# A change to a kernel

A Trainium2 kernel in raw Bass. Each change is traced through the code before it is run; then its result is given, and at the end why.

## The inputs

From the reference program:

~~~python
D_MODEL = 1024
BATCH = 1
SEQ = 128
DEPTH = 4
DEC_BATCH = 1
DEC_SEQ = 128
PAST_LEN = 128
GRID_W = 64
N_MIXERS = 3
N_DN = (DEPTH + 2) // 3
N_SC = (DEPTH + 1) // 3
N_NA = DEPTH // 3
N_DENSE = (DEPTH + 1) // 2
N_MOE = DEPTH // 2
DN_DK = 128
DN_DV = 128
DN_HEADS = D_MODEL // DN_DK
DN_CONV = 3
DN_CHUNK = 64
SC_CONV = 3
NA_HD = 64
NA_HEADS = D_MODEL // NA_HD
WIN_H = 8
WIN_W = 16
NA_QB = WIN_W
NA_KB = 2 * WIN_W
D_FF = 2816
N_EXPERTS = 8
TOP_K = 2
D_FF_EXPERT = 1408
EPS = 1e-6
NEG_INF = -1e30
kernel_name = "hybrid_diffusion_trunk_step"
~~~

The reference program's inputs, by name, type and shape:

~~~text
x_prompt: float32 [1, 128, 1024]
x_sample: float32 [1, 128, 1024]
state_dn: float32 [1, 2, 2, 8, 128, 128]
cache_na_k: float32 [1, 1, 16, 128, 64]
cache_na_v: float32 [1, 1, 16, 128, 64]
c: float32 [1, 1024]
c_ctx: float32 [1024]
ada_w: float32 [4, 1024, 6144]
ada_b: float32 [4, 6144]
norm_mix: float32 [4, 1024]
norm_ffn: float32 [4, 1024]
dn_w_in: float32 [2, 1024, 4096]
dn_w_ab: float32 [2, 1024, 32]
dn_conv: float32 [2, 3, 3072]
dn_a_log: float32 [2, 2, 8]
dn_dt_bias: float32 [2, 2, 8]
dn_norm: float32 [2, 128]
dn_w_out: float32 [2, 1024, 1024]
sc_w_in: float32 [1, 1024, 3072]
sc_conv: float32 [1, 3, 1024]
sc_w_out: float32 [1, 1024, 1024]
na_w_qkv: float32 [1, 1024, 3072]
na_q_norm: float32 [1, 64]
na_k_norm: float32 [1, 64]
na_rpb: float32 [1, 16, 15, 31]
na_w_out: float32 [1, 1024, 1024]
ff_w_gu: float32 [2, 1024, 5632]
ff_w_down: float32 [2, 2816, 1024]
moe_router: float32 [2, 1024, 8]
moe_w_gu: float32 [2, 8, 1024, 2816]
moe_w_down: float32 [2, 8, 1408, 1024]
~~~

## The kernel

This version passes the check below. Parts that the changes do not touch are left out, as marked.

~~~python
from contextlib import ExitStack
import numpy as np
import concourse.bass as bass
from concourse import mybir
ALU = mybir.AluOpType
ACT = mybir.ActivationFunctionType
AX = mybir.AxisListType
F32 = mybir.dt.float32
P = 128
DM = 1024
KC = DM // P
T = 128
NT = 2 * T
DEPTH = 4
# ... lines 15 to 17 left out
DFF, DFE, NE, TOP_K = 2816, 1408, 8, 2
# ... lines 19 to 22 left out
SLOTS = 11
SLOT = 3072
# ... lines 25 to 30 stand in the diff
C_CAP = C_RK + NE * NE
NCONST = C_CAP + 2 * P
# ... lines 33 to 77 left out
        self.first, self.slot, self.before, self.arrived = [], [], [], []
        self.scratch, self.scratch_before, self.moe_slot, self.moe_before = {}, {}, {}, {}
        self.ada = {}
        holder, landed, ptr, held, k = [None] * SLOTS, [0] * SLOTS, 0, [], 0
# ... lines 82 to 118 left out
PLAN = Plan()
DN_LAYERS = [l for l in range(DEPTH) if KIND[l] == "dn"]
def trunk(nc, a, outs):
    y_p, y_s, new_dn, new_k, new_v = outs
    with ExitStack() as ctx:
        def sb(name, shape):
            return ctx.enter_context(nc.sbuf_tensor(name, shape, F32))
        def sem(name):
            return ctx.enter_context(nc.semaphore(name))
        ring = sb("ring", [P, SLOTS, SLOT])
        xT = sb("xT", [P, KC, NT])
        hT = sb("hT", [P, KC, NT])
        cst = sb("cst", [P, NCONST])
        par = sb("par", [P, 8, P])
        mods = sb("mods", [P, DEPTH, 6 * KC, 2])
# ... lines 134 to 145 stand in the diff
        tri = [cst[:, C_TF:C_TF + P], cst[:, C_TB:C_TB + P]]
        blk64 = cst[:, C_BLK:C_BLK + P]
        identc = cst[:, C_IDC:C_IDC + HB]
# ... lines 149 to 151 left out
        def wk(off, *dims):
            n = int(np.prod(dims))
            assert off + n <= 10240
            v = work[:, off:off + n]
            if len(dims) == 1:
                return v
            names = "abcd"[:len(dims)]
            return v.rearrange("p (%s) -> p %s" % (" ".join(names), " ".join(names)),
                               **dict(zip(names, dims)))
# ... lines 161 to 171 left out
        xtok = wk(0, 2, DM)
        prow = wk(2048, 9, P)
        gate_s = wk(W1, 3, NT)
# ... lines 175 to 189 stand in the diff
        sc_y = wk(W3, 2, 2, NT)
        qT, kT, zT = wk(W1, KC, NT), wk(W2, KC, NT), wk(W3, KC, NT)
        vtok = wk(W4, H, 2, P)
# ... lines 193 to 202 left out
        kv_out, y_out = sem("kv_out"), sem("y_out")
        unit_done = sem("unit_done")
        p_pro, p_ss, p_gu, p_ab, p_at = (sem("p_" + n) for n in ("pro", "ss", "gu", "ab", "at"))
# ... lines 206 to 210 left out
        d_chain, d_pro, d_x, d_h, d_prod, d_act, d_mix, d_conv, d_l2, d_vt, d_kt, d_ct = (
            sem("d_" + n) for n in ("chain", "pro", "x", "h", "prod", "act", "mix", "conv", "l2",
                                    "vt", "kt", "ct"))
        d_gate, d_fin, d_nx = sem("d_gate"), sem("d_fin"), sem("d_nx")
        d_dec, d_qd, d_m, d_r0, d_v = (sem("d_" + n) for n in ("dec", "qd", "m", "r0", "v"))
        d_loc, d_max, d_p, d_pt = (sem("d_" + n) for n in ("loc", "max", "p", "pt"))
        a_chain, a_pro, a_sq, a_rs, a_h, a_pj, a_sl, a_silu, a_l2sq, a_l2n, a_l2r, a_gate = (
# ... lines 218 to 229 stand in the diff
        SL0 = {0: 0, 3: 12}
        L20 = {0: 0, 2: 12, 3: 20}
        VT0, KT0 = {0: 0, 2: 4, 3: 8}, {0: 0, 2: 2, 3: 4}
        MIX0 = {0: 0, 1: 4, 3: 8}
# ... lines 234 to 239 stand in the diff
        def nth(hd, k, per):
            return 2 * per * (hd // 2) + 2 * k + hd % 2 + 1
        def spread(pairs, x, n):
            at = n * pairs + x
# ... lines 244 to 246 left out
        def sv(i, *dims):
            n = int(np.prod(dims))
            v = sm[:, i, 0:n]
            if len(dims) == 1:
                return v
            names = "abcd"[:len(dims)]
            return v.rearrange("p (%s) -> p %s" % (" ".join(names), " ".join(names)),
                               **dict(zip(names, dims)))
        DTB, EXPA, U_, BCP, MAX0, AU, EX, LN1, EB, G_, B1, BETA, GC, TG, EG, KD, NEG_EG, BKD = range(18)
        LG, CMB, MX4, GQ, SEL, MX = range(18, 24)
# ... lines 257 to 267 left out
        def ROWS512(l, core=False):
# ... lines 269 to 279 left out
        def pair(t, w):
            return t[:, 2 * w:2 * w + 2, :].rearrange("p c n -> p (c n)")
        block = ctx.enter_context(nc.Block())
        @block.sync
        def _(sp):
# ... lines 285 to 287 left out
            done = [0]
            def slot_free(n):
                if PLAN.before[n] is None:
                    return
# ... lines 292 to 298 stand in the diff
                    sp.wait_ge(a_mix, KC)
                    sp.wait_ge(kv_out, 32)
                else:
                    sp.wait_ge(d_mix, 4 if m == 0 else 12)
                    for out in state_out:
                        sp.wait_ge(out, 64 if m == 0 else 128)
            def panel(n, w, n0, width):
                slot_free(n)
                dst = ring[:, PLAN.slot[n], 0:KC * width].rearrange("p (k n) -> p k n", k=KC)
# ... lines 308 to 315 left out
            def ffn_unit(s, landed, gate, up, down):
                g = ring[:, s, 0:KC * P].rearrange("p (k n) -> p k n", k=KC)
                v = ring[:, s, KC * P:2 * KC * P].rearrange("p (k n) -> p k n", k=KC)
                sp.dma_start(g, gate).then_inc(landed, 16)
                sp.dma_start(v, up).then_inc(landed, 16)
                sp.dma_start(ring[:, s, 2 * KC * P:SLOT], down).then_inc(landed, 16)
            for l in range(DEPTH):
# ... lines 323 to 335 left out
                def dense(it, j):
                    gu, dn = a["ff_w_gu"][l // 2], a["ff_w_down"][l // 2]
                    c = it * DFE + j * P
                    ffn_unit(PLAN.slot[n0 + j], slot_in[PLAN.slot[n0 + j]],
# ... lines 340 to 352 stand in the diff
                        dense(0, j)
                    with sp.Fori(1, DFF // DFE) as it:
                        for j in range(SLOTS):
                            sp.wait_ge(unit_done, it * SLOTS + (n0 + j - SLOTS + 1))
                            dense(it, j)
                else:
                    for j in range(SLOTS):
                        if PLAN.moe_before[l][j]:
# ... lines 361 to 371 stand in the diff
            sp.wait_ge(d_fin, 4)
            sp.dma_start(y_s[0], xtok[:, 1, :]).then_inc(y_out, 16)
            sp.wait_ge(y_out, 32)
        @block.gpsimd
        def _(po):
# ... lines 377 to 397 left out
            def dn_states(l):
# ... lines 399 to 401 left out
                for d in range(2):
                    po.dma_start(S0(l)[:, d], a["state_dn"][0, j, d].rearrange("h k v -> k h v")) \
                        .then_inc(s0_in, 16)
                for h in range(H):
                    po.wait_ge(a_o, H * i + h + 1)
# ... lines 407 to 412 stand in the diff
                po.dma_start(rpb_sb[3 * h:3 * h + 3, 48:79], a["na_rpb"][0, h, WIN_H - 2:WIN_H + 1, :]) \
                    .then_inc(rpb_in, 16)
            po.wait_ge(rpb_in, 16 * NH)
            po.dma_start(rpad.rearrange("r (c u) -> r c u", u=127),
# ... lines 417 to 422 stand in the diff
            for r in range(2):
                for r2 in range(2):
                    src = bass.AP(rpad.tensor, (r2 - r + 1) * GRID_W * 127 + 63,
# ... lines 426 to 434 left out
            po.wait_ge(d_kt, KT0[2] + 2)
            po.dma_start(new_k[0, 0].rearrange("h t d -> t h d"),
                         ktok_na.rearrange("p (h d) -> p h d", h=NH)).then_inc(kv_out, 16)
            po.wait_ge(kv_out, 32)
# ... lines 439 to 444 stand in the diff
        def _(pe):
            def mm(out, lhsT, rhs, start=True, stop=True, **kw):
                return pe.matmul(out, lhsT, rhs, start=start, stop=stop, **kw)
# ... lines 448 to 587 left out
                    def f(h, p, hd, X, Y, Z):
                        pe.wait_ge(a_ut, nth(hd, lev - 1, LEV))
                        for c, r in blocks():
                            ins = mm(ps[r, X, HB * c:HB * c + HB], AT(l, p)[r, c, r], UT(l, p)[r, 0, c, :])
                        ins.then_inc(p_w, 1)
                    return f
                def s_ut(lev):
                    def f(h, p, hd, X, Y, Z):
                        pe.wait_ge(d_m, nth(hd, lev - 1, LEV - 1))
                        last = lev == LEV - 1
                        if not last:
                            for c, r in blocks():
                                mm(utps(Y, 0, c, r), UT(l, p)[r, 1, c, :], MW(l, p)[r, c, :], False, False,
                                   skip_group_check=True)
                        for c, r in blocks():
                            ins = mm(utps(Y, 1, c, r), MW(l, p)[r, c, :], UT(l, p)[r, 1, c, :], False, last,
                                     skip_group_check=True)
                        ins.then_inc(p_ut, 1)
# ... lines 606 to 744 left out
            def experts(l):
# ... lines 746 to 764 left out
                mm(ps[:, 3, 16:24], ones, sel[:, 0, :], True, False)
# ... lines 766 to 862 stand in the diff
                def gate_up(it, j, first):
                    n = n0 + j
                    pe.wait_ge(slot_in[PLAN.slot[n]], it * 48 + PLAN.arrived[n])
# ... lines 866 to 876 left out
                def down(it, j, start=False, stop=False):
                    pe.wait_ge(d_act, it * SLOTS + (c0 + j + 1))
                    w = ring[:, PLAN.slot[n0 + j], 2 * KC * P:SLOT]
                    for k in range(KC):
                        ins = mm(ps[:, 2 + k // 2, (k % 2) * NT:(k % 2 + 1) * NT], w[:, k * P:(k + 1) * P],
                                 act_s[:, j % 3, :], start and k % 2 == 0, stop, skip_group_check=True)
                    return ins.then_inc(unit_done, 1)
# ... lines 884 to 917 left out
        def _(act):
            chained = [0]
            def link(ins):
                chained[0] += 1
                ins.then_inc(a_chain, 1)
                act.wait_ge(a_chain, chained[0])
            def f(out, in_, fn, **kw):
                return act.activation(out, in_, fn, **kw)
# ... lines 926 to 1075 left out
            done = [0]
            def experts(l):
                i, q0 = l // 2, done[0]
                act.wait_ge(moe["d_lg"], i + 1)
                f(sv(CMB, 16), sv(CMB, 16), ACT.Exp).then_inc(moe["a_lg"], 1)
# ... lines 1081 to 1125 stand in the diff
                    act.wait_ge(p_gu, it * SLOTS + (c0 + j + 1))
                    if not first or j >= 3:
                        act.wait_ge(d_act, it * SLOTS + (c0 + j - last_in(j) + 1))
                    f(gate_s[:, j % 3, :], ps[:, FB[j % 3], 0:NT], ACT.Silu).then_inc(a_silu, 1)
# ... lines 1130 to 1140 left out
        def _(dve):
            chained = [0]
            def link(ins):
                chained[0] += 1
                ins.then_inc(d_chain, 1)
                dve.wait_ge(d_chain, chained[0])
# ... lines 1147 to 1273 left out
                def col(k, d, g, h):
                    n = (2 * d + g) * H + h
                    return sv(k, 32)[:, n:n + 1]
# ... lines 1277 to 1310 left out
                    def f(h, p, hd, X, Y, Z):
                        dve.wait_ge(p_w, nth(hd, lev - 1, LEV - 1))
                        tt(four(MW(l, p)), ps[:, X, 0:4 * HB].rearrange("p (d g n) -> p d g n", d=2, g=2), level(lev),
                           ALU.mult).then_inc(d_m, 1)
# ... lines 1315 to 1418 left out
            def routing(l):
# ... lines 1420 to 1428 left out
                lower = cst[:, C_RK:C_RK + 64].rearrange("p (e f) -> p e f", e=NE)
# ... lines 1430 to 1433 left out
                sel, mx = sv(SEL, 16), sv(MX, 4)
                dve.tensor_reduce(sel, rk[:, 0].rearrange("p g e f -> p (g e) f"), AX.X, ALU.add)
                link(dve.tensor_reduce(mx[:, 0:2], lg, AX.X, ALU.max))
                ts(sel, sel, float(TOP_K), None, ALU.is_lt).then_inc(moe["d_sel"], 1)
                dve.wait_ge(moe["d_sel"], i + 1)
                tt(e, lg, mx[:, 0:2, None].to_broadcast([P, 2, NE]), ALU.subtract).then_inc(moe["d_lg"], 1)
                dve.wait_ge(moe["a_lg"], i + 1)
# ... lines 1441 to 1464 stand in the diff
                def col(t, g, q):
                    return t[:, g, q:q + 1] if isinstance(q, int) else t[:, g, bass.ds(q, 1)]
                def chosen(q, r, first):
# ... lines 1468 to 1531 stand in the diff
                    dve.wait_ge(a_silu, it * SLOTS + (c0 + j + 1))
                    if not first or j >= 3:
                        dve.wait_ge(unit_done, it * SLOTS + (PLAN.first[l]["ffn"] + j - last_in(j) + 1))
# ... lines 1535 to 1575 left out
~~~

## The check

Each version is built for the chip and then run in the instruction-level simulator with its race detector on. The run must end, and the outputs must be finite and agree with the reference within bounds. A version can fail by a data race, a semaphore race, a deadlock, NaN or inf, wrong values, a read of memory that it has not written, or a refusal by the build. The simulator fills memory that was never written with NaN and refuses most reads of bytes that still belong to an earlier tile. The race detector takes semaphore waits and drains, with what follows from them, as order. Queue order serves between TensorE's matmuls and transposes, except in the row-tile case below; on another engine it does not order a compute instruction's write after an earlier compute instruction's read, whatever the distance. It also counts as data races, when nothing orders them, two engines on one PSUM bank and 32-partition quadrant, reads included; two matmuls from different row tiles of one tiling mode into one bank and quadrant; and two Pool instructions in which different Q7 cores both read or both write the same 16 partitions, the cores being counted from each operand's start partition. A wait on an engine's compute instruction covers its earlier compute instructions. Most reads of SBUF or PSUM bytes last written under another tensor's name are refused, padding included.

## Change 1, to the kernel above

~~~diff
--- before.py
+++ after.py
@@ -25,6 +25,10 @@
 SCR = 3
 LEV = 6
 HB = 64
+CAP, BLK, GW, DW = 96, 32, 384, 256
+STEPS, QUARTER = 3, 256
+EXTRA = 5
+COLS = NE + EXTRA + 1
 KIND = ["dn", "sc", "na", "dn"]
 C_ID, C_ONE, C_TF, C_TB, C_BLK, C_NAM, C_IDC, C_LEV = 0, 128, 256, 384, 512, 640, 768, 832
 C_RK = C_LEV + LEV * 2 * HB
@@ -134,12 +138,14 @@
         gscs = sb("gscs", [P, DEPTH, 2, KC, 2])
         csil = sb("csil", [P, 2, KC])
         eps = sb("eps", [P, 1])
+        tick = sb("tick", [P, 1])
         work = sb("work", [P, 10240])
         wab = sb("wab", [P, KC, 32])
         rout = sb("rout", [P, KC, NE])
         arow = sb("arow", [P, 32])
         sm = sb("sm", [P, 24, 32])
         ps = ctx.enter_context(nc.psum_tensor("ps", [P, 8, 512], F32))
+        y_rows = nc.dram_tensor("y_rows", ((NE + EXTRA) * CAP, DM), F32, kind="Internal").ap()
         rpad = nc.dram_tensor("rpb_rows", (NH * 3, GRID_W * 127), F32, kind="Internal").ap()
         ident = cst[:, C_ID:C_ID + P]
         ones = cst[:, C_ONE:C_ONE + P]
@@ -175,15 +181,22 @@
         act_s = wk(W1 + 768, 3, NT)
         rstd = wk(W1 + 1536, NT)
         h_tok = wk(0, 2, DM)
-        xg = wk(2048, KC, P)
-        y_sum = wk(3072, KC, NT)
-        y_e = wk(5120, DM)
-        G_sel, G_cmb = wk(6144, 2, P), wk(6400, 2, P)
-        S_cmb = wk(6656, NT)
-        mg_s, ma_s, ma_T = wk(6912, 2, P), wk(7168, 2, P), wk(7424, 2, P)
+        xg = wk(2048, KC, CAP)
+        ma_s, ma_T, mg_s = wk(2816, STEPS, GW), wk(3968, STEPS, GW), wk(5120, GW)
+        y_e = wk(5504, STEPS, QUARTER)
+        G_sel = wk(6272, 2, CAP)
+        y_hi, y_lo, y_tok = wk(0, 2, DM), wk(2048, 2, DM), wk(4096, 2, DM)
         iota = wk(7680, P)
-        slotv, combv = wk(7808, 2, 2 * NE + 1), wk(7842, 2, 2 * NE + 1)
-        rk = wk(7876, 2, 2, NE * NE).rearrange("p a b (e f) -> p a b e f", e=NE)
+        rk = wk(6464, 2, 2, NE * NE).rearrange("p a b (e f) -> p a b e f", e=NE)
+        slotv, combv, cand = wk(7808, 2, COLS), wk(7836, 2, COLS), wk(7864, 2, 2 * NE)
+        over = wk(7896, 2 * NE)
+        place, before_e = wk(7912, 2 * NE), wk(6720, 2, NE * NE).rearrange("p a (e f) -> p a e f", e=NE)
+        pick, picked = wk(7928, EXTRA, 2 * NE), wk(6848, 2, EXTRA * 2 * NE)
+        col_v, col_w = wk(8008, 2, COLS), wk(8036, 2, COLS)
+        hi_lo, w_hi_lo = wk(8064, 2, 2), wk(8068, 2, 2)
+        experts_f = wk(8072, COLS)
+        rows_at = wk(8086, 2, 2).bitcast(mybir.dt.uint32)
+        order_e = wk(8090, COLS).bitcast(mybir.dt.int32)
         rounds = wk(8132, 1).bitcast(mybir.dt.int32)
         sc_b, sc_c = wk(W1, 2, 2, NT), wk(W1 + 1024, 2, 2, NT)
         sc_cu = wk(W2, 2, 2, 2, 130)
@@ -218,12 +231,12 @@
             sem("a_" + n) for n in ("chain", "pro", "sq", "rs", "h", "pj", "sl", "silu", "l2sq", "l2n", "l2r", "gate"))
         a_dec, a_qe, a_ut, a_y, a_z, a_o = (sem("a_" + n) for n in ("dec", "qe", "ut", "y", "z", "o"))
         a_cp, a_exp, a_pt, a_mix = (sem("a_" + n) for n in ("cp", "exp", "pt", "mix"))
-        o_z = sem("o_z")
+        o_z, filled = sem("o_z"), sem("filled")
         moe_in = [sem(f"moe_in{x}") for x in range(SLOTS)]
         moe = {n: sem(f"m_{n}") for n in
-             ("p_gu", "p_tr", "p_down", "p_sc", "p_st", "p_ga", "p_ht", "p_rt",
-              "a_silu", "a_at", "a_y", "a_s", "a_xg", "a_ht", "a_lg",
-              "d_act", "d_y", "d_sc", "d_gc", "d_g", "d_xg", "d_ht", "d_sel", "d_np", "d_lg")}
+             ("p_gu", "p_tr", "p_dn", "p_ga", "p_ht", "p_rt", "p_yt",
+              "a_silu", "a_at", "a_y", "a_xg", "a_ht", "a_lg", "a_hi",
+              "d_act", "d_y", "d_g", "d_xg", "d_ht", "d_sel", "d_np", "d_lg", "d_idx", "d_yt", "y_out", "o_all", "y_in0", "y_in1")}
         ctx.enter_context(nc.allow_non_contiguous_dma("weight panels and small parameters"))
         PE_STEPS, AT_STEP = 16, [0, 1, 3, 5, 7, 9, 11, 14]
         PJ0 = {0: 0, 1: 16, 2: 24, 3: 36}
@@ -234,6 +247,10 @@
         SMALL = {0: 48, 1: 64, 3: 112}
         FFN0 = {0: 0, 2: 22}
         FB = [0, 1, 7]
+        GU_FREE = {0: 1, 1: 2, 4: 3, 5: 4, 2: 5, 3: 6, 6: 5, 7: 6}
+        DN_FREE = {8: 2, 9: 3, 10: 4}
+        GATE, UP, GATE_D, UP_D = [0, 4, 6], [1, 5, 7], 2, 3
+        PG, PU = [0, 2, 0], [1, 3, 1]
         ROWS = [64, 64, 64, 64, 73, 24, 2, 73]
         def last_in(j):
             return 3 if j >= 3 else {0: 2, 1: 2, 2: 5}[j]
@@ -292,7 +309,10 @@
                 free(*PLAN.before[n])
             def free(kind, m):
                 if kind == "moe":
-                    sp.wait_ge(moe["p_down"], done[0] * SLOTS + (m - SLOTS + 1))
+                    if m in GU_FREE:
+                        sp.wait_ge(moe["p_gu"], done[0] * 6 + (GU_FREE[m] - 6))
+                    else:
+                        sp.wait_ge(moe["p_dn"], done[0] * 4 + (DN_FREE[m] - 4))
                 elif kind == "unit":
                     sp.wait_ge(unit_done, m + 1)
                 elif m == 1:
@@ -340,13 +360,25 @@
                              gu[:, bass.ds(c, P)].rearrange("(k p) n -> p k n", p=P),
                              gu[:, bass.ds(c + DFF, P)].rearrange("(k p) n -> p k n", p=P),
                              dn[bass.ds(c, P), :])
-                def expert(it, j):
+                def expert(e, j):
                     gu, dn = a["moe_w_gu"][l // 2], a["moe_w_down"][l // 2]
-                    e, x = bass.ds(it, 1), PLAN.moe_slot[l][j]
-                    ffn_unit(x, moe_in[x],
-                             gu[e, :, j * P:(j + 1) * P].rearrange("e (k p) n -> p (e k) n", p=P),
-                             gu[e, :, DFE + j * P:DFE + (j + 1) * P].rearrange("e (k p) n -> p (e k) n", p=P),
-                             dn[e, j * P:(j + 1) * P, :].rearrange("e p n -> (e p) n"))
+                    e, x = bass.ds(e, 1), PLAN.moe_slot[l][j]
+                    def columns(c, width):
+                        sp.dma_start(ring[:, x, 0:KC * width].rearrange("p (k n) -> p k n", k=KC),
+                                     gu[e, :, c:c + width].rearrange("e (k p) n -> p (e k) n", p=P)).then_inc(moe_in[j], 16)
+                    def down(c, n, at):
+                        sp.dma_start(ring[:, x, at:at + n * DM].rearrange("p (c n) -> p c n", c=n),
+                                     dn[e, c * P:(c + n) * P, :].rearrange("e (c p) n -> p (e c) n", p=P)) \
+                            .then_inc(moe_in[j], 16)
+                    if j in GATE:
+                        columns(GW * GATE.index(j), GW)
+                    elif j in UP:
+                        columns(DFE + GW * UP.index(j), GW)
+                    elif j in (GATE_D, UP_D):
+                        columns((DFE if j == UP_D else 0) + 3 * GW, DW)
+                        down(j - GATE_D, 1, KC * DW)
+                    else:
+                        down(3 * j - 22, 3, 0)
                 if l % 2 == 0:
                     for j in range(SLOTS):
                         slot_free(n0 + j)
@@ -361,11 +393,15 @@
                             free(*PLAN.moe_before[l][j])
                         expert(0, j)
                     sp.wait_ge(moe["d_np"], l // 2 + 1)
-                    n_more = sp.value_load(rounds[0:1, 0:1], min_val=NE - 1, max_val=2 * NE - 1)
+                    n_more = sp.value_load(rounds[0:1, 0:1], min_val=NE - 1, max_val=NE - 1 + EXTRA)
                     with sp.Fori(0, n_more) as r:
-                        for j in range(SLOTS):
-                            sp.wait_ge(moe["p_down"], (done[0] + r) * SLOTS + (j + 1))
-                            expert((r + 1) % NE, j)
+                        e = sp.value_load(order_e[0:1, bass.ds(r + 1, 1)], min_val=0, max_val=NE - 1)
+                        for j in (0, 1, 4, 5, 2, 3, 6, 7, 8, 9, 10):
+                            if j in GU_FREE:
+                                sp.wait_ge(moe["p_gu"], (done[0] + r) * 6 + GU_FREE[j])
+                            else:
+                                sp.wait_ge(moe["p_dn"], (done[0] + r) * 4 + DN_FREE[j])
+                            expert(e, j)
                     done[0] = sp.snap(done[0] + n_more + 1)
             sp.wait_ge(d_fin, 2)
             sp.dma_start(y_p[0], xtok[:, 0, :]).then_inc(y_out, 16)
@@ -407,6 +443,26 @@
                     po.dma_start(new_dn[0, j, :, h].rearrange("d k v -> k d v"), STG(l, h % 2)) \
                         .then_inc(state_out[h % 2], 16)
             dn_small(0)
+            po.memset(tick[0:1, :], 0.0).then_inc(moe["y_out"], 64)
+            for x in range(4):
+                po.dma_start(y_rows[NE * CAP + 120 * x:NE * CAP + 120 * (x + 1), :], a["x_prompt"][0, 0:120, :]) \
+                    .then_inc(filled, 16)
+            done = [0]
+            def experts(l):
+                i, q0 = l // 2, done[0]
+                po.wait_ge(moe["d_np"], i + 1)
+                n_more = po.value_load(rounds[0:1, 0:1], min_val=NE - 1, max_val=NE - 1 + EXTRA)
+                done[0] = po.snap(q0 + n_more + 1)
+                po.wait_ge(moe["y_out"], done[0] * 64 + 64)
+                po.tensor_tensor(tick[0:1, :], iota[0:1, 0:1], iota[0:1, 0:1], ALU.mult).then_inc(moe["o_all"], 1)
+                po.wait_ge(moe["d_idx"], i + 1)
+                po.wait_ge(moe["o_all"], i + 1)
+                po.wait_ge(filled, 64)
+                for g in range(2):
+                    for dst, x in ((y_hi, 0), (y_lo, 1)):
+                        po.indirect_dma_start(dst[:, g, :], None, y_rows,
+                                              bass.IndirectOffsetOnAxis(ap=rows_at[:, g, x:x + 1], axis=0)) \
+                            .then_inc(moe[f"y_in{g}"], 16)
             po.memset(rpb_sb[0:48, :], 0.0).then_inc(o_z, 1)
             po.wait_ge(o_z, 1)
             for h in range(NH):
@@ -417,6 +473,7 @@
                          rpb_sb[0:48, None, :].to_broadcast([48, GRID_W, 127])).then_inc(rpb_rows, 16)
             dn_states(0)
             po.dma_start(rout[:], a["moe_router"][0].rearrange("(k p) n -> p k n", p=P)).then_inc(small_in, 16)
+            experts(1)
             assert PLAN.scratch_before[2] == "moe"
             po.wait_ge(d_x, 16)
             po.wait_ge(rpb_rows, 16)
@@ -439,6 +496,7 @@
             dn_small(1)
             dn_states(3)
             po.dma_start(rout[:], a["moe_router"][1].rearrange("(k p) n -> p k n", p=P)).then_inc(small_in, 16)
+            experts(3)
             for out in state_out:
                 po.wait_ge(out, 8 * H * len(DN_LAYERS))
         @block.tensor
@@ -766,97 +824,101 @@
                 mm(ps[:, 3, 16:24], ones, sel[:, 1, :], False, True)
                 mm(ps[:, 3, P:2 * P], ones, tri[0]).then_inc(moe["p_rt"], 1)
                 pe.wait_ge(moe["d_np"], i + 1)
-                n_more = pe.value_load(rounds[0:1, 0:1], min_val=NE - 1, max_val=2 * NE - 1)
                 def gather(half):
                     for c in range(4):
                         k = 4 * half + c
                         for g in range(2):
-                            ins = mm(ps[:, 4 + half, c * P:(c + 1) * P], h_tok[:, g, k * P:(k + 1) * P],
+                            ins = mm(ps[:, 7 - 5 * half, c * CAP:(c + 1) * CAP], h_tok[:, g, k * P:(k + 1) * P],
                                      G_sel[:, g, :], g == 0, g == 1)
                     ins.then_inc(moe["p_ga"], 1)
+                def weights(j, width):
+                    return ring[:, PLAN.moe_slot[l][j], 0:KC * width].rearrange("p (k n) -> p k n", k=KC)
+                def down_rows(c):
+                    j, at = (GATE_D + c, KC * DW) if c < 2 else (8 + (c - 2) // 3, (c - 2) % 3 * DM)
+                    return ring[:, PLAN.moe_slot[l][j], at:at + DM]
+                def landed(q, j):
+                    pe.wait_ge(moe_in[j], q * (32 if j in (GATE_D, UP_D) else 16)
+                               + (32 if j in (GATE_D, UP_D) else 16))
+                def columns(q, s, j, j_d, bank):
+                    landed(q, j)
+                    if s == 0:
+                        landed(q, j_d)
+                    w, w_d = weights(j, GW), weights(j_d, DW)
+                    for k in range(KC):
+                        for b in range(STEPS):
+                            mm(ps[BLK * b:BLK * (b + 1), bank, 0:GW], xg[:, k, BLK * b:BLK * (b + 1)], w[:, k, :],
+                               k == 0, k == KC - 1)
+                        ins = mm(ps[CAP:P, bank, 0:DW], xg[:, k, BLK * s:BLK * (s + 1)], w_d[:, k, :],
+                                 k == 0, k == KC - 1)
+                    ins.then_inc(moe["p_gu"], 1)
+                def gate_up(q, s, first):
+                    if s == 0:
+                        pe.wait_ge(moe["a_xg"], q + (i + 1))
+                        pe.wait_ge(moe["d_xg"], q + (i + 1))
+                    if s == 2:
+                        pe.wait_ge(moe["d_act"], q * 3 + 1)
+                    columns(q, s, GATE[s], GATE_D, PG[s])
+                    columns(q, s, UP[s], UP_D, PU[s])
+                def turn(q, s):
+                    pe.wait_ge(moe["d_act"], q * 3 + (s + 1))
+                    if s > 0:
+                        pe.wait_ge(moe["a_at"], q * 3 + s)
+                    for c in range(2):
+                        pe.transpose(ps[:, 6, c * P:(c + 1) * P], ma_s[:, s, c * P:(c + 1) * P], ident)
+                    pe.transpose(ps[:, 6, 2 * P:2 * P + CAP], ma_s[0:CAP, s, 2 * P:3 * P], ident[0:CAP, 0:CAP]) \
+                        .then_inc(moe["p_tr"], 1)
+                def down(q, s, first):
+                    if s < 3:
+                        pe.wait_ge(moe["a_at"], q * 3 + (s + 1))
+                    if s == 0 and not first:
+                        pe.wait_ge(moe["a_y"], q)
+                        pe.wait_ge(moe["d_y"], q)
+                    for j in {0: (8,), 1: (9,), 2: (10,), 3: ()}[s]:
+                        landed(q, j)
+                    for c in range(3 * s, min(3 * s + 3, 11)):
+                        w = down_rows(c)
+                        for b in range(STEPS):
+                            x = P * (c % 3) + BLK * b if s < 3 else P * (c - 9) + CAP
+                            lhsT = ma_T[:, s if s < 3 else b, x:x + BLK]
+                            for g in range(4):
+                                ins = mm(ps[BLK * g:BLK * (g + 1), 4 + b // 2, QUARTER * (b % 2):QUARTER * (b % 2 + 1)],
+                                         lhsT, w[:, QUARTER * g:QUARTER * (g + 1)], c == 0 and b % 2 == 0, c == 10,
+                                         skip_group_check=True)
+                    ins.then_inc(moe["p_dn"], 1)
+                def body(q, first):
+                    gate_up(q, 0, first)
+                    gate_up(q, 1, first)
+                    turn(q, 0)
+                    down(q, 0, first)
+                    gate_up(q, 2, first)
+                    turn(q, 1)
+                    down(q, 1, first)
+                    pe.wait_ge(moe["d_g"], q + (i + 2))
+                    gather(0)
+                    gather(1)
+                    turn(q, 2)
+                    down(q, 2, first)
+                    down(q, 3, first)
                 pe.wait_ge(moe["a_ht"], 2 * i + 2)
                 pe.wait_ge(moe["d_ht"], 2 * i + 2)
                 pe.wait_ge(moe["d_g"], q0 + (i + 1))
                 gather(0)
                 gather(1)
-                def gate_up(q, j, first):
-                    x = PLAN.moe_slot[l][j]
-                    pe.wait_ge(moe_in[x], q * 48 + 48)
-                    if j == 0:
-                        pe.wait_ge(moe["a_xg"], q + (i + 1))
-                        pe.wait_ge(moe["d_xg"], q + (i + 1))
-                    if not first or j >= 2:
-                        pe.wait_ge(moe["d_act"], q * SLOTS + (j - 1 if j >= 2 else -j))
-                    w = ring[:, x, 0:2 * KC * P].rearrange("p (v k n) -> p v k n", v=2, k=KC)
-                    for k in range(KC):
-                        ins = mm(ps[:, j % 2, 0:2 * P], xg[:, k, :], w[:, :, k, :], k == 0, k == KC - 1)
-                    ins.then_inc(moe["p_gu"], 1)
-                def turn(q, j, first):
-                    pe.wait_ge(moe["d_act"], q * SLOTS + (j + 1))
-                    if not first or j >= 2:
-                        pe.wait_ge(moe["a_at"], q * SLOTS + (j - 1 if j >= 2 else -j))
-                    pe.transpose(ps[:, 6 + j % 2, 0:P], ma_s[:, j % 2, :], ident).then_inc(moe["p_tr"], 1)
-                def down(q, j, first):
-                    pe.wait_ge(moe["a_at"], q * SLOTS + (j + 1))
-                    if j == 0 and not first:
-                        pe.wait_ge(moe["a_y"], q)
-                        pe.wait_ge(moe["d_y"], q)
-                    w = ring[:, PLAN.moe_slot[l][j], 2 * KC * P:SLOT]
-                    for x in range(2):
-                        ins = mm(ps[:, 2 + x, :], ma_T[:, j % 2, :], w[:, 512 * x:512 * x + 512],
-                                 j == 0, j == SLOTS - 1)
-                    ins.then_inc(moe["p_down"], 1)
-                def scatter(q, m):
-                    if m == 0:
-                        pe.wait_ge(moe["a_y"], q + 1)
-                        pe.wait_ge(moe["d_y"], q + 1)
-                        pe.wait_ge(moe["a_s"], q + 1)
-                    if m >= 2:
-                        pe.wait_ge(moe["d_sc"], q * 4 + (m - 1))
-                    for c in range(2):
-                        k = 2 * m + c
-                        ins = mm(ps[:, 4 + m % 2, c * NT:(c + 1) * NT], y_e[:, k * P:(k + 1) * P], S_cmb)
-                    ins.then_inc(moe["p_sc"], 1)
-                def body(q, first):
-                    for j in range(SLOTS):
-                        gate_up(q, j, first)
-                        if j >= 1:
-                            turn(q, j - 1, first)
-                        elif not first:
-                            turn(q - 1, SLOTS - 1, False)
-                        if j >= 2:
-                            down(q, j - 2, first)
-                        elif not first:
-                            down(q - 1, SLOTS - 2 + j, False)
-                        if 3 <= j < 7 and not first:
-                            scatter(q - 1, j - 3)
-                        if j == 7:
-                            pe.wait_ge(moe["d_gc"], q + 1)
-                            if not first:
-                                pe.wait_ge(moe["d_sc"], q * 4 - 1)
-                            for g in range(2):
-                                ins = pe.transpose(ps[:, 4, g * P:(g + 1) * P], G_cmb[:, g, :], ident)
-                            ins.then_inc(moe["p_st"], 1)
-                        if j == 8:
-                            pe.wait_ge(moe["a_s"], q + 1)
-                            pe.wait_ge(moe["d_g"], q + (i + 2))
-                            gather(0)
-                        if j == 9:
-                            if not first:
-                                pe.wait_ge(moe["d_sc"], q * 4)
-                            gather(1)
                 body(q0, True)
+                pe.wait_ge(moe["d_np"], i + 1)
+                n_more = pe.value_load(rounds[0:1, 0:1], min_val=NE - 1, max_val=NE - 1 + EXTRA)
                 with pe.Fori(0, n_more) as r:
                     body(q0 + 1 + r, False)
-                last = pe.snap(q0 + n_more)
-                end = done[0] = pe.snap(last + 1)
-                turn(last, SLOTS - 1, False)
-                down(last, SLOTS - 2, False)
-                down(last, SLOTS - 1, False)
-                pe.wait_ge(moe["a_xg"], end + (i + 1))
-                pe.wait_ge(moe["d_xg"], end + (i + 1))
-                for m in range(4):
-                    scatter(last, m)
+                done[0] = pe.snap(q0 + n_more + 1)
+                pe.wait_ge(moe["a_xg"], done[0] + (i + 1))
+                pe.wait_ge(moe["d_xg"], done[0] + (i + 1))
+                for g in range(2):
+                    pe.wait_ge(moe["d_yt"], 2 * i + g + 1)
+                    for k in range(KC):
+                        ins = pe.transpose(ps[:, 2 * g + k // 4, (k % 4) * P:(k % 4 + 1) * P],
+                                           y_tok[:, g, k * P:(k + 1) * P], ident)
+                        if k % 4 == 3:
+                            ins.then_inc(moe["p_yt"], 1)
             def ffn(l):
                 n0, c0 = PLAN.first[l]["ffn"], FFN0[l]
                 revs = DFF // DFE
@@ -1081,45 +1143,58 @@
                 for m in range(0, 4, 2):
                     act.wait_ge(moe["p_ht"], 4 * i + m + 1)
                     f(h_tok[:, m // 2, 0:512], ps[:, 4 + m, :], ACT.Copy).then_inc(moe["a_ht"], 1)
-                def tokens(q, first):
+                def tokens(q):
                     act.wait_ge(moe["p_ga"], q * 2 + (2 * i + 1))
+                    f(xg[:, 0:4, :].rearrange("p k n -> p (k n)"), ps[:, 7, 0:4 * CAP], ACT.Copy).then_inc(moe["a_xg"], 1)
+                def gated(q, s, first):
+                    act.wait_ge(moe["p_gu"], q * 6 + (2 * s + 1))
+                    if not first or s > 0:
+                        act.wait_ge(moe["d_act"], q * 3 + s)
+                    f(mg_s[0:CAP, DW:GW], ps[0:CAP, PG[s], DW:GW], ACT.Silu)
+                    f(mg_s[:, 0:DW], ps[:, PG[s], 0:DW], ACT.Silu).then_inc(moe["a_silu"], 1)
+                def turned(q, s, first):
+                    act.wait_ge(moe["p_tr"], q * 3 + (s + 1))
                     if not first:
-                        act.wait_ge(moe["p_gu"], q * SLOTS)
-                    f(xg[:, 0:4, :].rearrange("p k n -> p (k n)"), ps[:, 4, :], ACT.Copy).then_inc(moe["a_xg"], 1)
-                def turned(q, j, first):
-                    act.wait_ge(moe["p_tr"], q * SLOTS + (j + 1))
-                    if not first or j >= 2:
-                        act.wait_ge(moe["p_down"], q * SLOTS + (j - 1 if j >= 2 else -j))
-                    f(ma_T[:, j % 2, :], ps[:, 6 + j % 2, 0:P], ACT.Copy).then_inc(moe["a_at"], 1)
+                        act.wait_ge(moe["p_dn"], q * 4)
+                    f(ma_T[:, s, 0:2 * P + CAP], ps[:, 6, 0:2 * P + CAP], ACT.Copy).then_inc(moe["a_at"], 1)
                 def output(q):
-                    act.wait_ge(moe["p_down"], q * SLOTS + SLOTS)
-                    f(y_e[:, 0:512], ps[:, 2, :], ACT.Copy).then_inc(moe["a_y"], 1)
-                def body(q, first):
-                    for j in range(SLOTS):
-                        act.wait_ge(moe["p_gu"], q * SLOTS + (j + 1))
-                        if not first or j >= 2:
-                            act.wait_ge(moe["d_act"], q * SLOTS + (j - 1 if j >= 2 else -j))
-                        f(mg_s[:, j % 2, :], ps[:, j % 2, 0:P], ACT.Silu).then_inc(moe["a_silu"], 1)
-                        if j >= 1:
-                            turned(q, j - 1, first)
-                        elif not first:
-                            turned(q - 1, SLOTS - 1, False)
-                        if j == 1 and not first:
-                            output(q - 1)
-                        if j == 7:
-                            act.wait_ge(moe["p_st"], q + 1)
-                            f(S_cmb, ps[:, 4, 0:NT], ACT.Copy).then_inc(moe["a_s"], 1)
-                    tokens(q + 1, False)
-                tokens(q0, True)
+                    act.wait_ge(moe["p_dn"], q * 4 + 4)
+                    act.wait_ge(moe["y_out"], q * 64 + 64)
+                    f(y_e[:, 0:2, :].rearrange("p b n -> p (b n)"), ps[:, 4, :], ACT.Copy).then_inc(moe["a_y"], 1)
+                def store(q, r):
+                    act.wait_ge(moe["a_y"], q + 1)
+                    act.wait_ge(moe["d_y"], q + 1)
+                    for x in range(4):
+                        act.dma_start(y_rows[bass.ds(r * CAP, CAP), QUARTER * x:QUARTER * (x + 1)]
+                                      .rearrange("(b t) n -> t b n", b=STEPS), y_e[BLK * x:BLK * (x + 1)]) \
+                            .then_inc(moe["y_out"], 16)
+                def body(r, first):
+                    q = q0 + r
+                    if not first:
+                        output(q - 1)
+                    gated(q, 0, first)
+                    if not first:
+                        store(q - 1, r - 1)
+                    gated(q, 1, first)
+                    turned(q, 0, first)
+                    gated(q, 2, first)
+                    turned(q, 1, first)
+                    tokens(q + 1)
+                    turned(q, 2, first)
+                tokens(q0)
+                body(0, True)
                 act.wait_ge(moe["d_np"], i + 1)
-                n_more = act.value_load(rounds[0:1, 0:1], min_val=NE - 1, max_val=2 * NE - 1)
-                body(q0, True)
+                n_more = act.value_load(rounds[0:1, 0:1], min_val=NE - 1, max_val=NE - 1 + EXTRA)
                 with act.Fori(0, n_more) as r:
-                    body(q0 + 1 + r, False)
+                    body(r + 1, False)
                 last = act.snap(q0 + n_more)
-                end = done[0] = act.snap(last + 1)
-                turned(last, SLOTS - 1, False)
+                done[0] = act.snap(last + 1)
                 output(last)
+                store(last, n_more)
+                act.wait_ge(moe["d_idx"], i + 1)
+                for g in range(2):
+                    act.wait_ge(moe[f"y_in{g}"], 32 * (i + 1))
+                    f(y_hi[:, g, :], y_hi[:, g, :], ACT.Copy, scale=w_hi_lo[:, g, 0:1]).then_inc(moe["a_hi"], 1)
             def ffn(l):
                 c0 = FFN0[l]
                 def unit(it, j, first):
@@ -1441,24 +1516,75 @@
                 link(tt(sv(CMB, 16), sv(CMB, 16), sel, ALU.mult))
                 link(dve.tensor_reduce(mx[:, 2:4], e, AX.X, ALU.add))
                 link(dve.reciprocal(mx[:, 2:4], mx[:, 2:4]))
-                link(dve.memset(combv, 0.0))
-                link(dve.memset(slotv, -1.0))
-                for half in range(2):
-                    c = slice(NE * half, NE * half + NE)
-                    tt(combv[:, :, c], e, mx[:, 2:4, None].to_broadcast([P, 2, NE]), ALU.mult)
+                dve.memset(slotv[:, :, NE:COLS], -1.0)
+                link(dve.memset(combv[:, :, NE:COLS], 0.0))
+                tt(combv[:, :, 0:NE], e, mx[:, 2:4, None].to_broadcast([P, 2, NE]), ALU.mult)
                 dve.wait_ge(moe["p_rt"], 2 * i + 2)
                 link(tt(slotv[:, :, 0:NE], ps[:, 3, 0:16].rearrange("p (g e) -> p g e", g=2),
                         sv(SEL, 2, NE), ALU.mult))
                 link(ts(slotv[:, :, 0:NE], slotv[:, :, 0:NE], -1.0, None, ALU.add))
-                ts(slotv[:, :, NE:2 * NE], slotv[:, :, 0:NE], -float(P), None, ALU.add)
-                ts(iota, ps[:, 3, P:2 * P], -1.0, None, ALU.add)
-                link(dve.tensor_reduce(mx[:, 0:1], ps[:, 3, 16:24], AX.X, ALU.max))
-                link(ts(mx[:, 1:2], mx[:, 0:1], float(P), float(NE), ALU.is_gt, ALU.mult))
-                ts(rounds, mx[:, 1:2], float(NE - 1), None, ALU.add).then_inc(moe["d_np"], 1)
-                dve.wait_ge(moe["d_np"], i + 1)
+                link(ts(iota, ps[:, 3, P:2 * P], -1.0, None, ALU.add))
                 for m in range(1, 4, 2):
                     dve.wait_ge(moe["p_ht"], 4 * i + m + 1)
                     cp(h_tok[:, m // 2, 512:1024], ps[:, 4 + m, :]).then_inc(moe["d_ht"], 1)
+            def overflow(l):
+                i = l // 2
+                both = [P, 2, NE]
+                for x in range(2):
+                    ts(over[:, NE * x:NE * (x + 1)], ps[:, 3, 16:24], float(CAP * (x + 1)) + 0.5, None, ALU.is_gt)
+                    ins = ts(cand[:, :, NE * x:NE * (x + 1)], slotv[:, :, 0:NE], float(1 - CAP * (x + 1)), None, ALU.add)
+                link(ins)
+                lower = cst[:, C_RK:C_RK + 64].rearrange("p (e f) -> p e f", e=NE)
+                for x in range(2):
+                    ins = tt(before_e[:, x], over[:, None, NE * x:NE * (x + 1)].to_broadcast([P, NE, NE]), lower, ALU.mult)
+                link(ins)
+                mx = sv(MX, 4)
+                dve.tensor_reduce(place, before_e.rearrange("p a e f -> p (a e) f"), AX.X, ALU.add)
+                dve.tensor_reduce(mx[:, 0:1], over[:, 0:NE], AX.X, ALU.add)
+                link(dve.tensor_reduce(mx[:, 1:2], over, AX.X, ALU.add))
+                link(ts(place[:, NE:2 * NE], place[:, NE:2 * NE], mx[:, 0:1], None, ALU.add))
+                shape = [P, EXTRA, 2 * NE]
+                link(tt(pick, place[:, None, :].to_broadcast(shape), iota[:, 0:EXTRA, None].to_broadcast(shape),
+                        ALU.is_equal))
+                link(tt(pick, pick, over[:, None, :].to_broadcast(shape), ALU.mult))
+                four = [P, EXTRA, 2, NE]
+                by_e = pick.rearrange("p x (a e) -> p x a e", a=2)
+                part = picked.rearrange("p g (x c) -> p g x c", x=EXTRA)
+                for g in range(2):
+                    ins = tt(part[:, g], pick, cand[:, g, None, :].to_broadcast(shape), ALU.mult)
+                link(ins)
+                dve.tensor_reduce(slotv[:, :, NE:NE + EXTRA], part, AX.X, ALU.add).then_inc(d_chain, 1)
+                chained[0] += 1
+                dve.wait_ge(d_chain, chained[0])
+                link(ts(slotv[:, :, NE:NE + EXTRA], slotv[:, :, NE:NE + EXTRA], -1.0, None, ALU.add))
+                for g in range(2):
+                    ins = tt(part[:, g].rearrange("p x (a e) -> p x a e", a=2), by_e,
+                             combv[:, g, None, None, 0:NE].to_broadcast(four), ALU.mult)
+                link(ins)
+                link(dve.tensor_reduce(combv[:, :, NE:NE + EXTRA], part, AX.X, ALU.add))
+                cp(experts_f[:, 0:NE], iota[:, 0:NE])
+                link(tt(part[:, 0].rearrange("p x (a e) -> p x a e", a=2), by_e,
+                        iota[:, None, None, 0:NE].to_broadcast(four), ALU.mult))
+                link(dve.tensor_reduce(experts_f[:, NE:NE + EXTRA], part[:, 0], AX.X, ALU.add))
+                cp(order_e[:, 0:NE + EXTRA], experts_f[:, 0:NE + EXTRA])
+                ts(rounds, mx[:, 1:2], float(NE - 1), None, ALU.add).then_inc(moe["d_np"], 1)
+            def chosen_rows(l):
+                ts(col_v, slotv, -0.5, None, ALU.is_gt)
+                link(ts(col_w, slotv, float(CAP) - 0.5, None, ALU.is_lt))
+                link(tt(col_w, col_w, col_v, ALU.mult))
+                link(ts(experts_f, iota[:, 0:COLS], float(CAP), 1.0, ALU.mult, ALU.add))
+                link(tt(col_v, slotv, experts_f[:, None, :].to_broadcast([P, 2, COLS]), ALU.add))
+                link(tt(col_v, col_v, col_w, ALU.mult))
+                link(tt(col_w, col_w, combv, ALU.mult))
+                dve.tensor_reduce(hi_lo[:, :, 0], col_v, AX.X, ALU.max)
+                dve.tensor_reduce(hi_lo[:, :, 1], col_v, AX.X, ALU.add)
+                link(dve.tensor_reduce(w_hi_lo[:, :, 1], col_w, AX.X, ALU.add))
+                link(tt(col_v, col_v, hi_lo[:, :, 0:1].to_broadcast([P, 2, COLS]), ALU.is_equal))
+                link(tt(col_v, col_v, col_w, ALU.mult))
+                link(dve.tensor_reduce(w_hi_lo[:, :, 0], col_v, AX.X, ALU.add))
+                tt(w_hi_lo[:, :, 1], w_hi_lo[:, :, 1], w_hi_lo[:, :, 0], ALU.subtract)
+                link(tt(hi_lo[:, :, 1], hi_lo[:, :, 1], hi_lo[:, :, 0], ALU.subtract))
+                ts(rows_at, hi_lo, -1.0, None, ALU.add).then_inc(moe["d_idx"], 1)
             def experts(l):
                 i, q0 = l // 2, done[0]
                 routing(l)
@@ -1468,64 +1594,55 @@
                     if not first:
                         dve.wait_ge(moe["p_ga"], q * 2 + 2 * i)
                     for g in range(2):
-                        ins = ts(G_sel[:, g, :], iota, col(slotv, g, r), None, ALU.is_equal)
+                        ins = ts(G_sel[:, g, :], iota[:, 0:CAP], col(slotv, g, r), None, ALU.is_equal)
                     ins.then_inc(moe["d_g"], 1)
-                def weighted(q, r, first):
+                def tokens(q):
+                    dve.wait_ge(moe["p_ga"], q * 2 + (2 * i + 2))
+                    cp(xg[:, 4:8, :].rearrange("p k n -> p (k n)"), ps[:, 2, 0:4 * CAP]).then_inc(moe["d_xg"], 1)
+                def output(q):
+                    dve.wait_ge(moe["p_dn"], q * 4 + 4)
+                    dve.wait_ge(moe["y_out"], q * 64 + 64)
+                    cp(y_e[:, 2, :], ps[:, 5, 0:QUARTER]).then_inc(moe["d_y"], 1)
+                def gated(q, s, first):
+                    dve.wait_ge(moe["a_silu"], q * 3 + (s + 1))
+                    dve.wait_ge(moe["p_gu"], q * 6 + (2 * s + 2))
                     if not first:
-                        dve.wait_ge(moe["p_st"], q)
-                    for g in range(2):
-                        ins = ts(G_cmb[:, g, :], iota, col(slotv, g, r), col(combv, g, r),
-                                 ALU.is_equal, ALU.mult)
-                    ins.then_inc(moe["d_gc"], 1)
-                def tokens(q, first):
-                    dve.wait_ge(moe["p_ga"], q * 2 + (2 * i + 2))
-                    if not first:
-                        dve.wait_ge(moe["p_gu"], q * SLOTS)
-                    cp(xg[:, 4:8, :].rearrange("p k n -> p (k n)"), ps[:, 5, :]).then_inc(moe["d_xg"], 1)
-                def output(q):
-                    dve.wait_ge(moe["p_down"], q * SLOTS + SLOTS)
-                    cp(y_e[:, 512:1024], ps[:, 3, :]).then_inc(moe["d_y"], 1)
-                def add_up(q, m):
-                    dve.wait_ge(moe["p_sc"], q * 4 + (m + 1))
-                    t = pair(y_sum, m)
-                    tt(t, t, ps[:, 4 + m % 2, :], ALU.add).then_inc(moe["d_sc"], 1)
+                        dve.wait_ge(moe["p_tr"], q * 3 + (s - 2))
+                    tt(ma_s[0:CAP, s, DW:GW], mg_s[0:CAP, DW:GW], ps[0:CAP, PU[s], DW:GW], ALU.mult)
+                    tt(ma_s[:, s, 0:DW], mg_s[:, 0:DW], ps[:, PU[s], 0:DW], ALU.mult).then_inc(moe["d_act"], 1)
                 def body(r, first):
                     q = q0 + r
-                    for j in range(SLOTS):
-                        dve.wait_ge(moe["a_silu"], q * SLOTS + (j + 1))
-                        if not first or j >= 2:
-                            dve.wait_ge(moe["p_tr"], q * SLOTS + (j - 1 if j >= 2 else -j))
-                        tt(ma_s[:, j % 2, :], mg_s[:, j % 2, :], ps[:, j % 2, P:2 * P], ALU.mult) \
-                            .then_inc(moe["d_act"], 1)
-                        if j == 1 and not first:
-                            output(q - 1)
-                        if 3 <= j < 7 and not first:
-                            add_up(q - 1, j - 3)
-                        if j == 5:
-                            weighted(q, r, first)
-                        if j == 6:
-                            chosen(q + 1, r + 1, False)
-                    tokens(q + 1, False)
+                    if not first:
+                        output(q - 1)
+                    gated(q, 0, first)
+                    gated(q, 1, first)
+                    chosen(q + 1, r + 1, False)
+                    gated(q, 2, first)
+                    tokens(q + 1)
                 chosen(q0, 0, True)
-                link(dve.memset(y_sum, 0.0))
-                tokens(q0, True)
-                n_more = dve.value_load(rounds[0:1, 0:1], min_val=NE - 1, max_val=2 * NE - 1)
+                overflow(l)
+                tokens(q0)
+                chosen_rows(l)
+                n_more = dve.value_load(rounds[0:1, 0:1], min_val=NE - 1, max_val=NE - 1 + EXTRA)
                 body(0, True)
                 with dve.Fori(0, n_more) as r:
                     body(r + 1, False)
                 last = dve.snap(q0 + n_more)
-                end = done[0] = dve.snap(last + 1)
+                done[0] = dve.snap(last + 1)
                 output(last)
-                for m in range(4):
-                    add_up(last, m)
-                dve.wait_ge(moe["d_sc"], end * 4)
-                for b in range(4):
-                    for k in (2 * b, 2 * b + 1):
-                        for g in range(2):
-                            t = slice(g * P, (g + 1) * P)
-                            ins = stt(xT[:, k, t], y_sum[:, k, t], mods[:, l, 40 + k, g:g + 1], xT[:, k, t],
-                                      ALU.mult, ALU.add)
-                    ins.then_inc(d_x, 1)
+                for g in range(2):
+                    dve.wait_ge(moe["a_hi"], 2 * i + g + 1)
+                    stt(y_tok[:, g, :], y_lo[:, g, :], w_hi_lo[:, g, 1:2], y_hi[:, g, :], ALU.mult, ALU.add) \
+                        .then_inc(moe["d_yt"], 1)
+                for g in range(2):
+                    t = slice(g * P, (g + 1) * P)
+                    for b in range(4):
+                        dve.wait_ge(moe["p_yt"], 4 * i + 2 * g + b // 2 + 1)
+                        for k in (2 * b, 2 * b + 1):
+                            ins = stt(xT[:, k, t], ps[:, 2 * g + k // 4, (k % 4) * P:(k % 4 + 1) * P],
+                                      mods[:, l, 40 + k, g:g + 1], xT[:, k, t], ALU.mult, ALU.add)
+                        if g == 1:
+                            ins.then_inc(d_x, 1)
             def ffn(l):
                 c0, revs = FFN0[l], DFF // DFE
                 def unit(it, j, first):
~~~

### Trace

1. Hunks in diff order.
   - Constants: `CAP` 96, `BLK` 32, `GW` 384, `DW` 256, `EXTRA` 5, `COLS` 14.
   - Storage: `tick` in SBUF, `y_rows` of 13*96 = 1248 rows in DRAM.
   - `work` views are re-cut; `rk` moves and `y_hi`, `y_lo`, `y_tok` are overlaid.
   - Semaphores: `filled`, `y_out`, `o_all`, `y_in0/1`, `p_dn`, `p_yt`, `a_hi`, `d_yt`, `d_idx`; scatter ones go.
   - `sp`: slots 0-10 get new contents, freeing counts and run-time expert order.
   - `po`: `tick` memset, four fills, indirect gathers.
   - `pe`: column-tiled gate/up/down, banks 0-7.
   - `act`: silu, turn copies, stores.
   - `dve`: overflow, row choice, weighted final sum.

2. ring 135168, xT and hT 16384, cst 1920*4 = 7680, par 4096, mods 1536, gscs 512, csil 64, eps 4, tick 4, work 40960, wab 1024, rout 256, arow 128, sm 3072: 210888 bytes against about 212,800 (the Trainium skill's SBUF page gives about 208 KiB usable). About 1,900 bytes remain for the printed tensors.

3. Do the views overlap? xg ends at 2816, ma_s 3968, ma_T 5120, mg_s 5504, y_e 6272, G_sel 6464, rk 6720, before_e 6848, picked 7008. iota 7680-7808, slotv 7836, combv 7864, cand 7896, over 7912, place 7928, pick 8008, col_v 8036, col_w 8064, hi_lo 8068, w_hi_lo 8072, experts_f 8086, rows_at 8090, order_e 8104, rounds 8132. Only the three y overlays share bytes.

4. Weights. Slot 2 holds 8*256 + 1024 = 3072 words, exactly `SLOT`. `down(3 * j - 22, 3, 0)` gives chunks 2-4, 5-7, 8-10 in slots 8, 9, 10, as `down_rows` reads. Chunk 0 sits in slot 2, freed at p_gu 5; PE issues down(q,0) before gate_up(q,2), so p_gu 5 follows that read. Slot 8 is last read in down(q,1), and `DN_FREE` is 2. Slots 9 and 10 match at 3 and 4. `landed` for q=0 asks 32 of slots 2 and 3, two DMAs, and 16 of others. Reloads wait for consumption, so no early share of a later DMA can fill the count.

5. Accumulation bits. In `columns` each 32-partition quadrant is its own group, started at k = 0; the PSUM page makes zero regions bank by quadrant. In `down`, `c == 0 and b % 2 == 0` clears bank 4 for b=0, so b=1 overwrites at columns 256-511; b=2 starts bank 5. Correct.

6. Indices of ma_T. Chunk c ≤ 8 reads P*(c%3)+32b, at most 352, the copied width. Chunks 9 and 10 read step b at 96 or 224, where the D block of tokens 32b was transposed. ma_s rows 96-127 beyond column 256 are never written, but the third transpose takes `ma_s[0:CAP, ...]`. Every byte read is written.

7. Bank reuse. gate_up(q,2) rewrites 0 and 1 after d_act 3q+1, which follows a_silu. gather(1) writes bank 2 after d_g q+i+2, issued by DVE behind gated(q,1). gate_up(q+1,0) waits a_xg and d_xg, both behind gated(q,2). Bank 6: turn(q,0) follows down(q-1,2), which waited a_at 3q. Banks 4, 5: a_y q, d_y q. Bank 3 holds counts for `overflow`; gate_up(q0,1) is behind d_xg of tokens(q0), behind `overflow`. No collision pair found.

8. Is the removed `dve.wait_ge(moe["d_np"], i + 1)` missed? The value_load on DVE comes after tokens(q0), which waits p_ga, which PE issues after its own d_np wait, and after the links of `chosen_rows`. The order survives.

9. Counters. Layer base q0: p_ga 2*q0+2i, d_g q0+i, p_gu 6*q0, p_dn 4*q0. First trip q0=0, i=0: gather gives p_ga 2, tokens wait 1 and 2. Middle r=3: output(2) waits p_dn 12. Last r=n_more: chosen uses column n_more+1 ≤ 13 = COLS-1, whose slots are -1. order_e is read to index 12, 13 entries written.

10. y_out. The memset gives 64; output(0) asks 64, store(0) adds 64, output(1) asks 128. No second store group can be in flight, since a store needs a_y and d_y after that wait. Does a cycle arise? store(q-1) needs a_y and d_y of its own round and gated(q,0), which needs a_xg and d_xg from body q-1. It advances.

11. Overflow arithmetic. Count 110 on expert e: over at 96.5 true; cand = slot-95, picked and reduced by 1 gives slot-96, in 0..13; others stay negative. Slots ≥ 96 fail `CAP - 0.5` in the home column. hi is the larger row+1, lo the sum less hi, rows_at subtracts 1; weights follow. Row = 96*col + slot, and `(b t) n` stores row 32b+t from partition 32x+t. They agree.

12. Overlay lifetimes. `po` waits y_out of the last store; that follows p_dn, and with it PE reads of h_tok, ma_T, ma_s, plus both token copies into xg. y_tok covers y_e, whose store has landed; DVE reaches it through y_in and a_hi. Closed by `po.wait_ge(moe["y_out"], done[0] * 64 + 64)`.

13. Fills. `po` writes y_rows rows 768-1247 with `.then_inc(filled, 16)`; the only wait is `po.wait_ge(filled, 64)` before the gathers. Does store(q, r) with r ≥ 8 at layer 1 follow that? `act` waits a_y, d_y, y_out; none leads from `filled`, and the memset behind the first 64 precedes the fills. So an extra round at layer 1 writes rows 768 upward with no wait on `filled` before it. For r ≤ 7 the rows end at 767 and are disjoint; at layer 3 `act` has passed y_in, behind `filled`. Whether an expert gets above 96 of 256 tokens at layer 1 depends on data; the mean is 512/8 = 64. This stays open on the inputs.

14. Final banks 0-3: transposes wait d_xg and d_yt; DVE waits p_yt 4i+2g+b//2+1 before each half. d_x gets four counts with g=1, after g=0 was issued earlier on DVE. In order.

15. Weighing. Counts, banks and lifetimes close. The riskiest new access is the extra-round store into `y_rows` at layer 1, with no wait on `filled` before it; it matters only if an expert overflows 96 there. With eight regular rounds the stores end at row 767 and the gather is closed by `po.wait_ge(filled, 64)`. The forecast is a pass, with a data race as the main alternative.

Verdict before the run: it passes the check (chance of passing: 62 in 100).

### Result

The version passed the check. It also gave the right result on a Trainium2 chip.

## Why change 1 passed

A near version failed with a data race:

~~~text
RaceCondition: Single-core race (core 0)
WRITE(work) without proper synchronization with prior op WRITE(work) which is Pool instruction #35, but this WRITE is only synchronized with Pool instructions through #4.
Prior Instruction I-955 :  PL Memset out=[dt.float32@work_set+5504:[[10240, 1], [1, 1]]] mode=Const constant=0  update:S[m_y_out]+=64
Current Instruction I-9517 : ACT Activation wait:S[d_conv]>=8 out=[dt.float32@work_set+5120:[[10240, 128], [1, 512]]] in=[dt.float32@ring_set+1040:[[33792, 128], [1, 512]], 0, 1, 0] func=ActivationFunctionType.Silu  update:S[a_sl]++1
~~~

From that version to this one (the hunks that bear on the fault; 6 others are left out):

~~~diff
--- before.py
+++ after.py
@@ -145,5 +146,5 @@
         sm = sb("sm", [P, 24, 32])
         ps = ctx.enter_context(nc.psum_tensor("ps", [P, 8, 512], F32))
-        y_rows = nc.dram_tensor("y_rows", (COLS * CAP, DM), F32, kind="Internal").ap()
+        y_rows = nc.dram_tensor("y_rows", ((NE + EXTRA) * CAP, DM), F32, kind="Internal").ap()
         rpad = nc.dram_tensor("rpb_rows", (NH * 3, GRID_W * 127), F32, kind="Internal").ap()
         ident = cst[:, C_ID:C_ID + P]
~~~

The place most easily broken is the seed of `y_out`: waits such as `act.wait_ge(moe["y_out"], q * 64 + 64)` need 64 before any store, so one Pool instruction adds 64 early, and it writes some bytes. This version has `po.memset(tick[0:1, :], 0.0).then_inc(moe["y_out"], 64)`, and `tick` is a tensor of its own that no printed line of another engine touches.

In the near version the memset wrote one element at offset 5504 of `work`, where `y_e` begins in this version. The message names that pair: Pool I-955 at `work_set+5504` and ACT I-9517, a Silu writing 512 columns from 5120, hence 5120 to 5631. ACT was synchronized with Pool only through #4, while the memset is #35. `work` is shared by the earlier layers' views, so a Pool write there meets whichever engine uses those bytes.

The rule is the check's: a write must be ordered after an earlier write of the same bytes by waits or drains, except between TensorE's matmuls and transposes, where queue order serves (row tiles apart). The second `tick` line, the `po.tensor_tensor` that adds to `o_all`, likewise keeps a Pool write out of `work`; no run shows the alternative failing.

The one hunk printed above sizes `y_rows` without the last column; the message does not concern it.

The trace in hindsight. The forecast was right, but the trace passed over the deciding place: step 10 treats the memset only as a count of 64, and `tick` appears only in steps 1 and 2, so its separate bytes were never given as a reason.

Step 5 stands: it already says that b=2 starts bank 5.

Step 13's doubt is only partly settled. The run raised no race on `y_rows`, but which experts exceeded 96 tokens is not printed; a store with r of 8 or more at layer 1 still shows no printed wait leading from `filled`. The fills are issued early, before `dn_states(0)`, so an actual overlap is unlikely; not run.

Step 2 sums only the tensors that are printed, so its about 1,900 bytes are what remains beside them, not for them.

To carry over. When an instruction is added only to bump a semaphore, check the bytes it writes against every view of a shared buffer, earlier layers' included; a tensor of its own removes that hazard.
